# A change to a kernel

A Trainium2 kernel in raw Bass. Each change is traced through the code before it is run; then its result is given, and at the end why.

## The inputs

From the reference program:

~~~python
D_MODEL = 1024
BATCH = 1
SEQ = 512
DEPTH = 2
GRID_W = 64
CTX_LEN = 256
N_EVEN = (DEPTH + 1) // 2
N_ODD = DEPTH // 2
EPS = 1e-6
ML_HEADS = 4
ML_DK = 64
ML_DV = 128
ML_CHUNK = 64
SC_WIDTH = D_MODEL // 2
CONV_K = 3
HYB_SIZES = (ML_HEADS * ML_DK, ML_HEADS * ML_DK, ML_HEADS * ML_DV, ML_HEADS * ML_DV, 4 * ML_HEADS, SC_WIDTH, SC_WIDTH, SC_WIDTH)
HYB_IN = sum(HYB_SIZES)
HYB_OUT = ML_HEADS * ML_DV + SC_WIDTH
ATT_HEADS = 16
KV_HEADS = 4
HEAD_DIM = 64
ATT_IN = (ATT_HEADS + 2 * KV_HEADS) * HEAD_DIM
Q_BLOCK = 128
ROPE_THETA = 10000.0
MLP_HIDDEN = 4 * D_MODEL
DEPTH_2 = 1
CHUNK = 64
N_MEM = 256
SB_HEADS = 8
SB_HEAD_DIM = 64
SB_WIDTH = SB_HEADS * SB_HEAD_DIM
SB_BLOCK = 128
CONV_CH = 256
CONV_WIDTH = 31
SSM_CH = 256
SSM_GROUP = 16
SSM_GROUPS = SSM_CH // SSM_GROUP
SSM_STATE = 64
MIX_WIDTH = SB_WIDTH + CONV_CH + SSM_CH
IN_PROJ = 3 * SB_WIDTH + 2 * CONV_CH + SSM_CH
XA_HEADS = 4
XA_HEAD_DIM = D_MODEL // XA_HEADS
XA_WIDTH = XA_HEADS * XA_HEAD_DIM
def setup_inputs(seed=0):
    out = dict(first_inputs(seed))
    for name, value in second_inputs(seed + 1).items():
        if name != "x":
            out[name + "_2"] = value
    return out
def setup_inputs(seed=0):
    import zlib
    import numpy as np
    out = dict(_drawn_inputs(seed))
    spreads = {}
    factors = {'mlstm_norm_g': 6.261,
     'q_norm_g': 8.0,
     'k_norm_g': 8.0,
     'norm_mix_g_2': 6.666,
     'sb_q_norm_g_2': 8.0,
     'sb_k_norm_g_2': 8.0,
     'conv_dw_b_2': 7.826,
     'conv_ln_g_2': 8.0,
     'conv_ln_b_2': 8.0,
     'ssm_lam_re_2': 8.0,
     'ssm_lam_im_2': 3.111,
     'ssm_log_dt_2': 4.075,
     'ssm_b_re_2': 4.426,
     'ssm_b_im_2': 4.128,
     'ssm_c_re_2': 4.698,
     'ssm_c_im_2': 4.089,
     'branch_norm_g_2': 7.237,
     'norm_xa_g_2': 8.0,
     'norm_mem_g_2': 8.0,
     'xa_q_norm_g_2': 8.0,
     'xa_k_norm_g_2': 8.0,
     'norm_ffn_g_2': 8.0}
    for name, (base, spread) in spreads.items():
        noise = np.random.default_rng([zlib.crc32(name.encode()), seed]).standard_normal(out[name].shape)
        drawn = base * np.exp(spread * noise) if base else spread * noise
        out[name] = __import__('jax').numpy.asarray(drawn.astype(out[name].dtype))
    for name, factor in factors.items():
        out[name] = (out[name] * factor).astype(out[name].dtype)
    return out
~~~

## The kernel

This version passes the check below. Parts that the changes do not touch are left out, as marked.

~~~python
from contextlib import ExitStack
import numpy as np
import concourse.bass as bass
from concourse import mybir
F32 = mybir.dt.float32
F32R = mybir.dt.float32r
ALU = mybir.AluOpType
ACT = mybir.ActivationFunctionType
AX = mybir.AxisListType
P = 128
D = 1024
KC = D // P
# ... lines 13 to 15 left out
EPS = 1e-6
REG = {"c": (0, NCTX), "x": (NCTX, NT)}
# ... lines 18 to 21 left out
ATT_HEADS, KV_HEADS, HEAD_DIM = 16, 4, 64
# ... lines 23 to 39 left out
def column_numbers(spec):
# ... lines 41 to 44 left out
    numbers["total"] = at
    return numbers
PC = column_numbers([("ada_b", 96), ("n1g", 16), ("n2g", 16), ("conv_w", 12), ("mn_g", 4), ("gate_b", 4),
# ... lines 48 to 77 left out
def block_program(nc, wstream, adastream, xin, mem, cvec, pcols, consts, ropes, ssm_b, ssm_c, small, out):
    stack = ExitStack()
    with stack:
        sems = {}
        def S(name):
            if name not in sems:
                sems[name] = stack.enter_context(nc.semaphore(name))
            return sems[name]
# ... lines 86 to 106 left out
        PCT = sb("PCT", [P, PC["total"]])
# ... lines 108 to 133 left out
        PS = nc.alloc_psum_tensor("PS", [P, 8, 512], F32)
# ... lines 135 to 204 left out
        RN = tiny("RN", [P, 2, ML_HEADS])
        HS = sb("HS", [P, 6, ML_HEADS, ML_DV], offset=hb_at)
        DT = sb("DT", [P, 2, ML_HEADS, P], offset=hb_at + 12288)
        QW = sb("QW", [P, 2, 2, P], offset=hb_at + 16384)
        KW = sb("KW", [P, 2, ML_HEADS, 64], offset=hb_at + 18432)
        STATE = [sb("STATE0", [P, 2, 2 * (ML_DV + 1)], offset=hb_at + 20480),
                 sb("STATE1", [P, 2, 2 * (ML_DV + 1)], offset=arena + 67840)]
        JUNK = sb("JUNK", [P, ML_HEADS, P], offset=arena + 12288)
        SEL = [sb("SEL0", [100, ML_HEADS, 64], F32R, offset=rows_at + 1536),
               sb("SEL1", [100, ML_HEADS, 64], F32R, offset=hb_at + 22560)]
        CS = sb("CS", [P, 2, NX], offset=ada_at)
        QH = sb("QH", [P, KC, NX], F32R, offset=arena)
        QL = sb("QL", [P, KC, NX], F32R, offset=arena + 16384)
        QA = sb("QA", [P, KC, NX], offset=arena + 16384)
        KHL = sb("KHL", [P, KV_HEADS, NT], F32R, offset=arena + 32768)
        KH = sb("KH", [P, 2, NT], F32R, offset=arena + 63488)
        KL = sb("KL", [P, 2, NT], F32R, offset=cb_at)
        KA = sb("KA", [P, 2, NT], offset=cb_at)
        VH = sb("VH", [P, 6, KV_HEADS, P], F32R, offset=arena + 45056)
        VL = sb("VL", [P, 6, 256], F32R, offset=arena + 57344)
        VA = sb("VA", [P, 6, 256], offset=arena + 57344)
        R2 = sb("R2", [P, 2, NX], offset=ada_at + 4096)
        HT = sb("HT", [P, NX], offset=arena + 69632)
        def hsq(j, n):
            return X[:, 2 * (j % 2):2 * (j % 2) + n // NCTX, 0:NCTX]
        def hr(j, n):
            return X[:, 4 + 2 * (j % 2):4 + 2 * (j % 2) + n // NCTX, 0:NCTX]
        def spans(x):
            return x.rearrange("p (a n) -> p a n", n=NCTX)
        XR = sb("XR", [P, KC, NT], F32R, offset=base)
        HTL = sb("HTL", [P, NX], offset=ada_at + 6144)
        PH2 = sb("PH2", [P, 2, NT], F32R, offset=hb_at + 12288)
        PL2 = sb("PL2", [P, 2, NT], F32R, offset=hb_at + 18432)
        PA2 = sb("PA2", [P, 2, NT], offset=hb_at + 18432)
        PROBS = [(XR[:, 2 * i:2 * i + 2, 0:256], XR[:, 4 + 2 * i:6 + 2 * i, 0:256], X[:, 4 + 2 * i:6 + 2 * i, 0:256])
                 for i in range(2)]
        PROBS += [(PH2[:, :, 0:256], PL2[:, :, 0:256], PA2[:, :, 0:256])]
        QB = sb("QB", [P, 3, NX], F32R, offset=arena + 63488)
        QC = sb("QC", [P, 3, NX], F32R, offset=cb_at)
        RC = sb("RC", [P, NX], offset=cb_at + 6144)
        RD = sb("RD", [64, NX], offset=arena + 69632)
        SM = sb("SM", [P, ATT_HEADS * 4], F32R, offset=arena + 71680)
        IDR = sb("IDR", [P, P], F32R, offset=arena + 71936)
        def key_row(kv, kb):
            s = 3 * kv + kb // 2
            return H(s // 2)[:, s % 2, kb % 2 * P:(kb % 2 + 1) * P]
        def kv_of(n):
            return 2 * (n // 8) + n % 2
        def halves(x):
            return x.rearrange("p (a b) -> p a b", a=2)
        HJOBS = [(1 + c, r, KA[:, c, REG[r][0]:REG[r][1]], PC["kg"], r == "x") for c in range(2) for r in "xc"]
        HJOBS += [(3 + c, "x", QA[:, c, :], PC["qg"], True) for c in range(8)]
        HSPLIT = [(KH[:, c, REG[r][0]:REG[r][1]], KL[:, c, REG[r][0]:REG[r][1]]) for c in range(2) for r in "xc"]
# ... lines 258 to 263 stand in the diff
        SMALL = sb("SMALL", [P, 1536], offset=ada_at)
        PRM = sb("PRM", [P, 24, KC], offset=prm_at)
        KM = sb("KM", [P, KC, NCTX], offset=arena)
        VM = sb("VM", [P, 2, D], offset=arena + 8192)
        QS = sb("QS", [P, 4, NX], offset=arena + 16384)
        KS = sb("KS", [P, 4, NX], offset=arena + 24576)
        VS = sb("VS", [P, 4, NX], offset=arena + 32768)
        UU = sb("UU", [P, 2, NX], offset=arena + 40960)
        CY = sb("CY", [P, 2, NX], offset=arena + 45056)
        SQM = sb("SQM", [P, 2, NX], offset=arena + 24576)
        TB = sb("TB", [P, 4, NX], offset=arena + 28672)
        NTM = sb("NTM", [P, 3, NX], offset=arena + 53504)
        GT = sb("GT", [P, 2, NX], offset=arena + 36864)
        GR = sb("GR", [P, 2, NX], offset=arena + 67584)
        CH = sb("CH", [P, 2, NX + 32], offset=arena + 49152)
        YS = sb("YS", [P, 2, NX], offset=arena + 45056)
        SQ2 = sb("SQ2", [P, 2, NX], offset=arena + 53504)
        HR2 = sb("HR2", [P, 2, NX], offset=arena + 57600)
        HT2 = sb("HT2", [P, 2, NX], offset=arena + 61696)
        AB = sb("AB", [P, 2, 1280], offset=arena + 53504)
        SPB = sb("SPB", [P, 1280], offset=arena + 63744)
        TC = sb("TC", [P, KC, P], offset=cb_at)
        TS_ = sb("TS_", [P, KC, P], offset=cb_at + 4096)
        BT = sb("BT", [P, 2, KC, P], offset=ha_at + 8192)
        CC = sb("CC", [P, 2, KC, P], offset=ha_at + 16384)
        BX = sb("BX", [P, 2, 4, P], offset=arena + 68864)
        PX = sb("PX", [P, 2, KC, 64], offset=arena + 67840)
        DTM = sb("DTM", [P, 2, NX], offset=ha_at + 24576)
        IN = sb("IN", [P, 2, 2, NX], offset=ha_at + 28672)
        ZZ = sb("ZZ", [P, 2, NX], offset=ha_at + 38912)
        XX = sb("XX", [P, 2, NX], offset=ha_at + 43008)
        RSG = sb("RSG", [P, 3, NX], offset=arena + 61440)
        XQ = sb("XQ", [P, KC, NX], offset=arena + 16384)
        SQ3 = sb("SQ3", [P, 2, NX], offset=arena + 32768)
        HR3 = sb("HR3", [P, 2, NX], offset=arena + 36864)
        HT3 = sb("HT3", [P, 2, NX], offset=arena + 40960)
        XP = sb("XP", [P, 2, NCTX], offset=arena + 45056)
        XT = sb("XT", [P, 2, 2, NX], offset=arena + 49152)
        VB = sb("VB", [P, 2, NT], offset=arena + 61440)
        (R_DT, R_MAG, R_TH, R_COS, R_SIN, R_FR, R_FI, R_W0C, R_W7N, R_W7C, R_W7S, R_T0, R_T1, R_T2, R_T3, R_AR,
         R_AI) = range(17)
        def prm(i, c=None):
            return PRM[:, i, :] if c is None else PRM[:, i, c:c + 1]
        MIX_ORDER = [4, 5, 0, 1, 2, 3, 6, 7]
        MIX_GROUP = [0, 0, 1, 1, 1, 1, 2, 2]
        MIX_FIRST = [1, 0, 1, 0, 0, 0, 1, 0]
        MIX_LAST = [0, 1, 0, 0, 0, 1, 0, 1]
        MIX_FIRST, MIX_LAST = [bool(x) for x in MIX_FIRST], [bool(x) for x in MIX_LAST]
        MIX_DIM = [256, 512, 256]
        MIX_BANK = [4, 5, 7]
        GATE_BANK, VALUE_BANK = [7, 2], [0, 6]
        def mix_source(k):
            return CH[:, k, 0:NX] if k < 2 else QS[:, k - 2, :] if k < 6 else UU[:, k - 6, :]
        class Head:
            def __init__(self, name, jobs, sq, hr, ht):
                self.name, self.jobs, self.sq, self.hr, self.ht = name, jobs, sq, hr, ht
                self.first_square = [sum(len(j[1]) for j in jobs[:i]) for i in range(len(jobs) + 1)]
        jobs2 = [(i, [((QS if i < 4 else KS)[:, i % 4, :], PC["qs8"] if i < 4 else PC["sbkg"])], NX, C_BLK, HEAD_DIM)
# ... lines 322 to 349 left out
        def _(sp):
# ... lines 351 to 385 left out
            load(CS[:, :, :], ropes, "ropes_in")
# ... lines 387 to 435 left out
        def _(pool):
            def low(t, q=0):
                pool.wait_ge(S("w_hi"), q * 4 + t + 1)
                for half in (slice(0, TILE // 2), slice(TILE // 2, TILE)):
                    a = pool.tensor_tensor(HL[:, t % RING, 1, half], RAW[:, t % RAW_RING, half],
                                           HL[:, t % RING, 0, half].bitcast(F32), ALU.subtract)
# ... lines 442 to 461 left out
            for j, i in enumerate(CONV_ORDER):
                pool.wait_ge(S("conv_hi"), j + 1)
                pool.tensor_tensor(HB[:, i, 1, :], CO[:, i, :], HB[:, i, 0, :].bitcast(F32),
                                   ALU.subtract).then_inc(S("conv_lo"), 1)
            lows(25 + AHEAD, T_OUT1 + AHEAD)
            def head_low(j):
# ... lines 468 to 470 left out
                pool.tensor_tensor(lo, HJOBS[j][2], hi.bitcast(F32), ALU.subtract).then_inc(S("hn_low"), 1)
            head_low(6)
            for g in range(6 * ATT_HEADS):
# ... lines 474 to 477 left out
                pool.tensor_tensor(rest, full, high.bitcast(F32), ALU.subtract).then_inc(S("att_prob"), 1)
            lows(T_OUT1 + AHEAD, T_TURNS)
            linked = [0]
            def link(ins):
                linked[0] += 1
                ins.then_inc(S("pool_link"), 1)
                pool.wait_ge(S("pool_link"), linked[0])
# ... lines 485 to 494 left out
            def turn_sums(wide):
                c1, s1 = TC[:, :, wide:2 * wide], TS_[:, :, wide:2 * wide]
                tt(c1, c1, PX[:, 0, :, 0:wide], ALU.subtract)
# ... lines 498 to 501 left out
                tt(prm(R_W7C), prm(R_T0), prm(R_T1), ALU.subtract)
# ... lines 503 to 518 left out
        def _(pe):
# ... lines 520 to 619 left out
            def keep_clock(n, bk=4):
                for _ in range(n):
                    pe.matmul(PS[:, bk, 0:NCTX], const(C_ONE), CST[:, 0:2, :].rearrange("p n m -> p (n m)"), start=True, stop=True)
            def norm_sum(n, regions, squares=None):
# ... lines 624 to 629 left out
                if n != "0a":
                    keep_clock(2 if len(blocks) > 4 else 1)
# ... lines 632 to 636 left out
            def norm_spread(n, regions):
                if n != "0a":
                    keep_clock(2)
# ... lines 640 to 645 left out
                if n != "0a":
                    keep_clock(6 if n in ("0b", "1a") else 4)
# ... lines 648 to 780 left out
                if i == 8:
                    norm_spread("0a", "cx")
            for g in range(3):
                ada_columns(g)
            ready = norm_ready("0a")
            t = 0
            gemm_pair(t, "cx", H, ready=ready)
            for i in range(2, 5):
                gemm(t + i, "cx", H)
            t += 5
            gemm_banks(t, 4, (2, 3, 0, 1, 4, 5), (2, 3, 0, 1, 5, 6))
            t += 4
            for i in range(16):
                gemm(t, "cx", H)
                t += 1
                if i == 2:
                    key_turns()
                if i == 4:
                    row_turns()
            turn = mlstm()
            ready = None
            def mix0_ready(k):
                if k == 4 + CONV_ORDER[1]:
                    turn(4)
                if k == 0:
                    turn(5)
                if k < 4:
                    pe.wait_ge(S("mix0_lo"), 6)
                else:
                    pe.wait_ge(S("conv_lo"), CONV_ORDER.index(k - 4) + 1)
            gemm_pair(t, "cx", H, ready=mix0_ready, order=[4 + i for i in CONV_ORDER[:2]] + [0, 1, 2, 3] + [4 + i for i in CONV_ORDER[2:]])
            for j in range(2, 8):
                gemm(t + j, "cx", H)
            t += 8
            mlp(0, t, "cx")
            t += 64
            norm_sum("1a", "cx")
            norm_spread("1a", "cx")
            gemm_wide(t, 2, 256, range(6), (0, 1, 2, 3, 4, 7), ready=norm_ready("1a"))
            t += 2
            def head_sum(j):
                lo, hi = REG[HJOBS[j][1]]
                pe.wait_ge(S("hn_square"), j + 1)
                if j == 0:
                    pe.wait_ge(S("free_V"), freed_by["V"][t])
                if j >= 2:
                    pe.wait_ge(S("hn_scaled"), j - 1)
                pe.matmul(spans(PS[:, 5 + 2 * (j % 2), 0:hi - lo]), const(C_BLK), hsq(j, hi - lo),
                          start=True, stop=True).then_inc(S("hn_sum"), 1)
            for i in range(1, SLOTS + 1):
                if i < SLOTS:
                    gemm(t, ["c", "x"] if i < 3 else "x", H)
                    t += 1
# ... lines 834 to 840 stand in the diff
            pe.wait_ge(S("act_once"), ACT_ONCE["att_fixed"])
            def rows_read(v):
                if v >= 0 and v % 5 == 4:
                    pe.wait_ge(S("att_shift"), v // 5 + 1)
                elif v >= 0:
                    pe.wait_ge(S("att_max"), 4 * (v // 5) + v % 5 + 1)
            def att_rows(n, b):
                v = 5 * n + b
                if b == 0:
                    pe.wait_ge(S(f"q_in{n % 3}"), 48 * (n // 3 + 1))
                rows_read(v - 2)
                for bk, lo, hi in ((0, 0, 512), (1, 512, NT)):
                    mm = pe.matmul(PS[:, 2 * (v % 2) + bk, 0:hi - lo], QB[:, n % 3, b * P:(b + 1) * P],
                                   KHL[:, kv_of(n), lo:hi], start=True, stop=True)
                mm.then_inc(S("att_rows"), 1)
            def att_turn(n):
                pe.wait_ge(S("att_max"), 4 * n + 4)
                for b in range(4):
                    mm = pe.matmul(PS[0:1, 2 * (n % 2), b * P:(b + 1) * P], SM[:, 4 * n + b:4 * n + b + 1],
                                   IDR[:, :], start=True, stop=True)
                mm.then_inc(S("att_turn"), 1)
            def att_scores(n, kb):
                g, kv = 6 * n + kb, kv_of(n)
                if g >= 2:
                    pe.wait_ge(S("att_exp"), g - 1)
                dst = PS[:, 4 + g % 2, :]
                pe.matmul(dst, KHL[:, kv, kb * P:(kb + 1) * P], QB[:, n % 3, :], start=True, stop=False)
                if kb == 0:
                    pe.wait_ge(S("att_shift"), n + 1)
                pe.matmul(dst, key_row(kv, kb), QC[:, n % 3, :], start=False, stop=True).then_inc(S("att_scores"), 1)
            def att_values(g):
                n, kb = g // 6, g % 6
                kv = kv_of(n)
                high, rest, _ = PROBS[g % 3]
                if kb == 0 and n >= 2:
                    pe.wait_ge(S("att_out"), n - 1)
                dst = halves(PS[:, 6 + n % 2, :])
                pe.wait_ge(S("att_ph"), g + 1)
                pe.matmul(dst, VH[:, kb, kv, :], high, start=(kb == 0), stop=False)
                pe.matmul(halves(PS[0:64, 6 + n % 2, :]), VL[:, kb, 64 * kv:64 * kv + 64], high,
                          start=False, stop=(kb == 5), skip_group_check=True)
                pe.wait_ge(S("att_prob"), g + 1)
                pe.matmul(dst, VH[:, kb, kv, :], rest, start=False, stop=(kb == 5)).then_inc(S("att_values"), 1)
            for b in range(4):
                att_rows(0, b)
            att_turn(0)
            for b in range(2):
                att_rows(1, b)
            for g in range(6 * ATT_HEADS):
                n, kb = g // 6, g % 6
                att_scores(n, kb)
                if g >= 3:
                    att_values(g - 3)
# ... lines 894 to 1126 left out
        def _(act):
            def high(t, q=0):
# ... lines 1129 to 1133 left out
                act.activation(HL[:, t % RING, 0, :], RAW[:, t % RAW_RING, :], ACT.Copy).then_inc(S("w_hi"), 1)
# ... lines 1135 to 1137 left out
            def evac(t, regions, dst, func=ACT.Copy, scale=1.0, sem="free_A"):
# ... lines 1139 to 1147 left out
            def rsqrt(parts, n, sem):
                for r, total in parts:
                    a = act.activation(r, total, ACT.Ln, scale=1.0 / n, bias=EPSC[:, 0:1])
# ... lines 1151 to 1158 left out
            def norm_high(n, k, regions, bias):
                act.wait_ge(S("norm_scaled"), of_norm(n, "scaled", k + 1))
                for r in regions:
# ... lines 1162 to 1164 left out
                    a = act.activation(H(k)[:, 0, lo:hi], norm_buffer(k)[:, lo:hi], ACT.Identity if bias else ACT.Copy, **f)
# ... lines 1166 to 1209 left out
            act.activation(CB[:, :, :], PS[:, 0:4, :].rearrange("p (v b) n -> p v (b n)", v=2),
                           ACT.Copy).then_inc(S("c_rows_read"), 1)
            norm_root("0a", "cx")
            for g in range(3):
# ... lines 1214 to 1216 left out
                act.activation(ROW[:, g * ADA_ROWS * P:(g + 1) * ADA_ROWS * P], PS[0:2, ROW_BANK[g], :],
                               ACT.Copy).then_inc(S("act_once"), 1)
# ... lines 1219 to 1229 left out
            for i in range(4):
# ... lines 1231 to 1240 left out
                if i == 2:
                    act.wait_ge(S("gate_rows"), 2)
                    act.activation(A8[0:36, :], RA[:, :], ACT.Copy).then_inc(S("row_hi"), 1)
                if i == 3:
                    act.wait_ge(S("dve_once"), ONCE["v_ones"])
                    for j, (b, bk) in enumerate(((2, 2), (3, 3), (0, 0), (1, 1), (4, 5), (5, 6))):
# ... lines 1247 to 1250 left out
                        a = act.activation(V1[:, b, :, 0:ML_DV], by_head(PS[:, bk, :]), ACT.Copy)
                    a.then_inc(S("free_V"), 4)
            for i in range(4):
# ... lines 1254 to 1259 left out
                if i == 0:
# ... lines 1261 to 1263 left out
                    for j in range(3):
                        a = act.activation(KTOK[:, 2 * j:2 * j + 2, :, :].rearrange("p b h n -> p (b h n)"), PS[:, 4 + j, :], ACT.Copy)
                    a.then_inc(S("act_once"), 1)
                if i == 1:
# ... lines 1268 to 1271 left out
                    act.activation(RHO[:, :, :, :], PS[:, 7, 96:120].rearrange("p (d c b) -> p d c b", d=2, c=2),
                                   ACT.Copy).then_inc(S("act_once"), 1)
                    act.wait_ge(S("gate_rows"), 4)
                    act.activation(M8[0:36, :], RM[:, :], ACT.Copy).then_inc(S("row_hi"), 1)
                    act.activation(RA[:, :], RA[:, :], ACT.Exp).then_inc(S("act_once"), 1)
                if i == 2:
                    act.wait_ge(S("gate_rows"), 5)
                    act.wait_ge(S("act_once"), ACT_ONCE["row_exp"])
                    act.activation(E8[0:36, :], RA[:, :], ACT.Copy).then_inc(S("row_hi"), 1)
                if i == 3:
                    act.wait_ge(S("gate_rows"), 6)
                    act.activation(NIDR[:, :], const(C_ID), ACT.Copy, scale=-1.0)
                    act.activation(SEL[0][:, :, :], T8[0:100, 0, :].unsqueeze(2).to_broadcast([100, ML_HEADS, 64]), ACT.Copy)
                    for d in range(2):
                        a = act.activation(MASKR[:, d, :], const(C_MF if d == 0 else C_MB), ACT.Copy)
# ... lines 1287 to 1296 left out
            def first_half(n):
                d, b = ML_STEPS[n]
                act.wait_ge(S("inverse"), n + 1)
                for h in range(ML_HEADS):
                    a = act.activation(HS[:, b, h, :], numerators()[:, h // 2, h % 2, 0:ML_DV], ACT.Copy,
# ... lines 1302 to 1315 left out
                act.wait_ge(S("h_rsqrt"), 2 * i + 1)
                act.activation(RT[:, i % 2, :], RT[:, i % 2, :], ACT.Exp, scale=-0.5).then_inc(S("h_rsqrt"), 1)
            def high_h(i):
                b = ML_STEPS[DONE[i]][1]
                act.wait_ge(S("h_out"), i + 1)
                act.activation(HA[:, :, 0, tok(b)], HS[:, b, :, :], ACT.Copy).then_inc(S("h_hi"), 1)
            def high_conv(i):
                act.activation(HB[:, i, 0, :], CO[:, i, :], ACT.Copy).then_inc(S("conv_hi"), 1)
            act.wait_ge(S("tile_done"), 25)
            for s in range(N_ML + 3):
                if s < N_ML:
                    decays(s)
                if s == 0:
                    act.activation(SEL[1][:, :, :], T8[0:100, 1, :].unsqueeze(2).to_broadcast([100, ML_HEADS, 64]),
                                   ACT.Copy).then_inc(S("act_once"), 1)
                if 1 <= s <= N_ML and not SECOND[s - 1]:
                    first_half(s - 1)
                if s == N_ML:
                    act.wait_ge(S("summed"), N_ML)
                    act.wait_ge(S("state_new"), states_until(N_ML))
                    for i in CONV_ORDER[:2]:
                        high_conv(i)
                if s - 1 in DONE:
                    squares(DONE.index(s - 1))
                if s - 3 in DONE:
                    high_h(DONE.index(s - 3))
            act.wait_ge(S("mix0_lo"), 6)
            for i in CONV_ORDER[2:]:
                high_conv(i)
            t = 25
            for i in range(8):
                tile(t)
                square("0b", i, 0, NT, "x_new", of_norm("0a", "x_new", i + 1))
                t += 1
            norm_root("0b", "cx")
            norm("0b", "cx", shift((0, 3)))
            mlp(0, t, "cx", "1a")
            t += 64
            norm_root("1a", "cx")
            norm("1a", "cx", shift((1, 0)))
            tile(t)
            tile(t + 1)
            t += 2
            def head_rsqrt(j):
                lo, hi = REG[HJOBS[j][1]]
                act.wait_ge(S("hn_sum"), j + 1)
                if j >= 2:
                    act.wait_ge(S("hn_scaled"), j - 1)
                r = hr(j, hi - lo)
                rsqrt([(r, spans(PS[:, 5 + 2 * (j % 2), 0:hi - lo]))], HEAD_DIM, "hn_rsqrt")
                act.wait_ge(S("hn_rsqrt"), 3 * j + 1)
                act.activation(r, r, ACT.Exp, scale=-0.5).then_inc(S("hn_rsqrt"), 1)
                act.wait_ge(S("hn_rsqrt"), 3 * j + 2)
# ... lines 1369 to 1374 stand in the diff
                               ACT.Copy).then_inc(S("act_once"), 1)
            def fixed_keys(k):
                act.activation(H(k)[64:P, :, 0:256], const(C_ID)[64:P, 64:65].unsqueeze(1).to_broadcast([64, 2, 256]), ACT.Copy)
            def fixed_queries():
                act.activation(IDR[:, :], const(C_ID), ACT.Copy)
                act.wait_ge(S("k_in"), 16 * 5 * KV_HEADS)
                act.activation(QC[64:P, :, :], const(C_ID)[64:P, 0:1].unsqueeze(1).to_broadcast([64, 3, NX]),
                               ACT.Copy).then_inc(S("act_once"), 1)
            def head_high(j):
                act.wait_ge(S("hn_ready"), j + 1)
                act.activation(HSPLIT[j][0], HJOBS[j][2], ACT.Copy).then_inc(S("hn_high"), 1)
            for i in range(1, SLOTS + 2):
                if i < SLOTS:
                    tile(t)
                    for j, (slot, r, dst, g, _) in enumerate(HJOBS):
                        if slot != i:
                            continue
                        src = bank(t % 2, r)
                        if j >= 2:
                            act.wait_ge(S("hn_sum"), j - 1)
                        act.activation(dst, src, ACT.Copy, scale=pc(g))
                        a = act.activation(hsq(j, dst.shape[-1]), spans(src), ACT.Square)
                        a.then_inc(S("hn_square"), 1)
                    act.wait_ge(S("hn_square"), sum(x[0] <= i for x in HJOBS))
                    act.sem_inc(S("free_A"), 1)
                    t += 1
                for j, job in enumerate(HJOBS):
                    if job[0] == i - 1:
                        head_rsqrt(j)
                if i == 1:
                    values_high()
                if 4 <= i < 10:
                    fixed_keys(i - 4)
                for j, job in enumerate(HJOBS[:-1]):
                    if job[0] == i - 3:
                        head_high(j)
                if i == SLOTS:
                    fixed_queries()
            def att_exp(g):
                high, _, full = PROBS[g % 3]
                act.wait_ge(S("att_scores"), g + 1)
                if g >= 3:
                    act.wait_ge(S("att_values"), g - 2)
                act.activation(full, halves(PS[:, 4 + g % 2, :]), ACT.Exp, scale=HEAD_DIM ** -0.5).then_inc(S("att_exp"), 1)
                act.wait_ge(S("att_exp"), g + 1)
                act.activation(high, full, ACT.Copy).then_inc(S("att_ph"), 1)
            def att_high(c):
                act.wait_ge(S("att_out"), 2 * c + 2)
                act.activation(H(c)[:, 0, NCTX:NT], RC[:, :], ACT.Copy).then_inc(S("att_high"), 1)
            for g in range(6 * ATT_HEADS):
                att_exp(g)
                n = g // 6
                if g % 6 == 3 and n == LATE_HIGH:
                    head_high(len(HJOBS) - 1)
# ... lines 1429 to 1441 left out
            def head_evac(hd, t, s, reg="x"):
# ... lines 1443 to 1449 left out
                act.activation(dst, bank(t % 2, reg), ACT.Copy, scale=pc(g))
# ... lines 1451 to 1453 left out
            def heads_rsqrt(hd, j):
# ... lines 1455 to 1458 left out
                rsqrt([(hd.hr[:, j % 2, 0:n], PS[:, 5 + 2 * (j % 2), 0:n])], dim, hd.name + "_rsqrt")
                act.wait_ge(S(hd.name + "_rsqrt"), (3 if hd is HEADS2 else 2) * j + 1)
                act.activation(hd.hr[:, j % 2, 0:n], hd.hr[:, j % 2, 0:n], ACT.Exp,
                               scale=-0.5).then_inc(S(hd.name + "_rsqrt"), 1)
                if hd is HEADS2:
                    act.wait_ge(S(hd.name + "_rsqrt"), 3 * j + 2)
                    act.activation(hd.ht[:, j % 2, 0:n], hd.hr[:, j % 2, 0:n], ACT.Square).then_inc(S(hd.name + "_rsqrt"), 1)
            norm_root("2a", "x")
            norm("2a", "x", None)
            for i in range(2):
                tile(t)
                act.activation(UU[:, i, :], bank(t % 2, "x"), ACT.Copy).then_inc(S("free_A"), 1)
# ... lines 1471 to 1478 left out
            for i in range(17):
# ... lines 1480 to 1483 left out
                else:
# ... lines 1485 to 1487 left out
                    for b in range(4):
# ... lines 1489 to 1492 left out
                        a = act.activation(VS[:, b, :], PS[:, b, :], ACT.Copy)
# ... lines 1494 to 1521 left out
            for g in range(4):
                act.wait_ge(S("bt_done"), g + 1)
                act.activation(BT[:, g // 2, 4 * (g % 2):4 * (g % 2) + 4, :],
                               PS[:, 4 + g % 2, :].rearrange("p (c n) -> p c n", n=P), ACT.Copy).then_inc(S("bt_ready"), 1)
# ... lines 1526 to 1565 left out
            def mix_high(k):
                act.wait_ge(S("mix_scaled"), k + 1)
                act.activation(H(MIX_ORDER[k])[:, 0, NCTX:NT], TB[:, k % 4, :], ACT.Copy).then_inc(S("mix_hi"), 1)
# ... lines 1569 to 1608 left out
            def xa_turned(n):
# ... lines 1610 to 1613 left out
                act.activation(XT[:, h % 2, :, b * P:(b + 1) * P], PS[:, 2 + n % 2, 0:NCTX].rearrange("p (k q) -> p k q", k=2),
                               ACT.Copy).then_inc(S("xa_turned"), 1)
            def xa_high(h):
                act.wait_ge(S("xa_values"), h + 1)
                for dc in range(2):
                    act.activation(H(2 * h + dc)[:, 0, NCTX:NT], PS[:, 4 + 2 * (h % 2) + dc, :],
                                   ACT.Copy).then_inc(S("xa_high"), 1)
# ... lines 1621 to 1643 left out
            def group(t, q, n, before):
                for j in range(n):
# ... lines 1646 to 1649 left out
                    act.activation(T2[:, j % 2, x], src, ACT.Copy)
# ... lines 1651 to 1653 left out
                    act.activation(HID[:, j, 0, x], VB[:, j % 2, x], ACT.Copy).then_inc(S("hid_hi"), 1)
# ... lines 1655 to 1661 left out
        def _(dve):
            linked = [0]
            def link(ins):
                linked[0] += 1
                ins.then_inc(S("dve_link"), 1)
                dve.wait_ge(S("dve_link"), linked[0])
            def newton(parts, n):
                for r, total, t in parts:
# ... lines 1670 to 1672 left out
            def newton_squared(parts, n):
                for r, total, t in parts:
                    a = dve.scalar_tensor_tensor(t, total, n * EPS, t, ALU.add, ALU.mult)
                link(a)
                for r, total, t in parts:
                    a = dve.scalar_tensor_tensor(r, t, 3.0 * n, r, ALU.subtract, ALU.mult)
                link(a)
            def refined(out, a, r, n):
                return dve.scalar_tensor_tensor(out, a, -0.5 / n, r, ALU.mult, ALU.mult)
# ... lines 1682 to 1689 left out
            def norm_root(n, regions):
# ... lines 1691 to 1695 left out
                link(dve.scalar_tensor_tensor(t, PS[:, 5, b], D * EPS, t, ALU.add, ALU.mult))
                dve.scalar_tensor_tensor(r, t, 3.0 * D, r, ALU.subtract, ALU.mult).then_inc(S("norm_root"), 1)
# ... lines 1698 to 1706 left out
            def norm_low(n, k, regions, bias):
                dve.wait_ge(S("norm_hi"), of_norm(n, "hi", k + 1))
                for r in regions:
                    lo, hi = REG[r]
                    high = H(k)[:, 0, lo:hi].bitcast(F32)
                    if bias:
                        a = dve.scalar_tensor_tensor(H(k)[:, 1, lo:hi], norm_buffer(k)[:, lo:hi], bias(k, "xc".index(r)),
                                                     high, ALU.add, ALU.subtract)
                    else:
                        a = dve.tensor_tensor(H(k)[:, 1, lo:hi], norm_buffer(k)[:, lo:hi], high, ALU.subtract)
# ... lines 1717 to 1751 left out
            def mlp(layer, t0, regions, next_norm):
                lo, hi = span(regions)
                free0 = freed_by["V"][t0]
                def quarter(q):
                    def low(j):
                        dve.wait_ge(S("hid_v"), q * 8 + 32 * layer + j + 1)
                        dve.wait_ge(S("hid_hi"), q * 8 + 32 * layer + j + 1)
                        dve.tensor_tensor(HID[:, j, 1, lo:hi], T2[:, j % 2, lo:hi],
                                          HID[:, j, 0, lo:hi].bitcast(F32), ALU.subtract).then_inc(S("hid_ready"), 1)
# ... lines 1761 to 1832 left out
            dve.memset(EPSC[:, :], EPS).then_inc(S("dve_once"), 1)
# ... lines 1834 to 1844 left out
            link(ts(prm(R_T3), prm(R_T3), 12582912.0, None, ALU.subtract, ALU.bypass))
# ... lines 1846 to 1857 left out
            ts(prm(R_AR), prm(R_AR), 1.0, None, ALU.subtract, ALU.bypass)
# ... lines 1859 to 1867 left out
            link(tt(prm(R_FI), prm(R_FI), prm(R_T3), ALU.subtract))
# ... lines 1869 to 1911 left out
            link(dve.scalar_tensor_tensor(RM[:, :], RM[:, :], 0.0, RB[:, :], ALU.min, ALU.subtract))
# ... lines 1913 to 1927 left out
            dve.tensor_tensor(RA[:, :], RA[:, :], RB[:, :], ALU.subtract).then_inc(S("gate_rows"), 1)
# ... lines 1929 to 1939 left out
            dve.tensor_tensor(RHOW[:, :], MU[:, 0, :], MU[:, 1, :], ALU.subtract)
# ... lines 1941 to 1943 left out
            link(dve.tensor_tensor(A8[64:100, :], RA[:, :], A8[0:36, :].bitcast(F32), ALU.subtract))
            dve.tensor_tensor(blocks(RA[:, :]), blocks(RA[:, :]), MU[:, 1, :].unsqueeze(2).to_broadcast([36, 6, P]),
                              ALU.subtract).then_inc(S("gate_rows"), 1)
            for i in range(4):
# ... lines 1948 to 1971 left out
                if i == 1:
                    dve.wait_ge(S("act_once"), ACT_ONCE["cols_read"])
                    dve.tensor_tensor(blocks(RA[:, :]), MU[:, 0, :].unsqueeze(2).to_broadcast([36, 6, P]), blocks(RM[:, :]),
                                      ALU.subtract).then_inc(S("gate_rows"), 1)
                    dve.wait_ge(S("row_hi"), 2)
                    dve.tensor_tensor(M8[64:100, :], RM[:, :], M8[0:36, :].bitcast(F32),
                                      ALU.subtract).then_inc(S("gate_rows"), 1)
                if i == 2:
                    dve.wait_ge(S("row_hi"), 3)
                    dve.tensor_tensor(E8[64:100, :], RA[:, :], E8[0:36, :].bitcast(F32),
                                      ALU.subtract).then_inc(S("gate_rows"), 1)
# ... lines 1983 to 2035 left out
                                  ALU.mult).then_inc(S("h_norm"), 1)
            def gated(i):
                b = ML_STEPS[DONE[i]][1]
                dve.wait_ge(S("h_turn"), i + 1)
                dve.tensor_tensor(HS[:, b, :, :], by_head(PS[:, TURN_BANK[i], :]), OG[:, :, tok(b)], ALU.mult).then_inc(S("h_out"), 1)
            def low_h(i):
                b = ML_STEPS[DONE[i]][1]
                dve.wait_ge(S("h_hi"), i + 1)
                dve.tensor_tensor(HA[:, :, 1, tok(b)], HS[:, b, :, :], HA[:, :, 0, tok(b)].bitcast(F32),
                                  ALU.subtract).then_inc(S("mix0_lo"), 1)
            dve.wait_ge(S("tile_done"), 25)
            dve.wait_ge(S("ada_done"), 2 * (40 - ADA_PE))
            for d in range(2):
                a = dve.memset(STATE[d][:, :, :], 0.0)
            link(a)
            for s in range(N_ML + 3):
                if s < N_ML:
                    weights(s)
                if s == 2:
                    out_gate(3)
                if 1 <= s <= N_ML:
                    inverse(s - 1)
                    if SECOND[s - 1]:
                        second_half(s - 1)
                    state(s - 1)
                if s - 2 in DONE:
                    normed(DONE.index(s - 2))
                if s - 3 in DONE:
                    gated(DONE.index(s - 3))
                    low_h(DONE.index(s - 3))
            modulation(0, ADA_FIRST, 40)
            t = 25
            residual_tiles(t, "cx", (0, 2), "0a", "0b")
            gains(0, 4, PC["n2g"])
            norm_root("0b", "cx")
            norm("0b", "cx", shift((0, 3)))
            for i in (46, 47):
                ada(i)
            modulation(0, 40, ADA_CHUNKS)
            t += 8
            mlp(0, t, "cx", "1a")
            t += 64
            modulation(1, 0, ADA_CHUNKS)
            gains(1, 1, PC["n1g"] + KC)
            norm_root("1a", "cx")
            norm("1a", "cx", shift((1, 0)))
            dve.wait_ge(S("tile_done"), t + 2)
            for i, bk in enumerate((0, 1, 2, 3, 4, 7)):
                a = dve.tensor_copy(VA[:, i, :], PS[:, bk, 0:256])
            a.then_inc(S("free_V"), 2)
            t += 2
            dve.wait_ge(S("ropes_in"), 16)
            def head_scale(j):
# ... lines 2089 to 2107 stand in the diff
                if part == 0:
                    link(dve.stream_shuffle(HTL[:, :], dst, SWAP))
                elif part == 1:
                    link(dve.tensor_tensor(HTL[:, :], HTL[:, :], CS[:, 1, :], ALU.mult))
                elif part == 2:
                    link(dve.tensor_tensor(dst, dst, CS[:, 0, :], ALU.mult))
                else:
                    dve.tensor_tensor(dst, dst, HTL[:, :], ALU.add).then_inc(S("hn_ready"), 1)
            def head_low(j):
                dve.wait_ge(S("hn_high"), j + 1)
                hi, lo = HSPLIT[j]
                dve.tensor_tensor(lo, HJOBS[j][2], hi.bitcast(F32), ALU.subtract).then_inc(S("hn_low"), 1)
            va, vl = (v[:, :, :].rearrange("p b (k d) -> p b k d", d=64) for v in (VA, VL))
            dve.wait_ge(S("act_once"), ACT_ONCE["v_high"])
            dve.tensor_tensor(vl, va, VH[:, :, :, 0:64].bitcast(F32), ALU.subtract).then_inc(S("dve_once"), 1)
            n_jobs = len(HJOBS)
            for i in range(n_jobs):
                head_scale(i)
                if i:
                    head_rope(i - 1)
                    dve.sem_inc(S("hn_ready"), 1)
                if 3 <= i < 9:
                    head_low(i - 3)
            dve.wait_ge(S("act_once"), ACT_ONCE["att_fixed"])
            def att_max(n, b):
                u = 4 * n + b
                dve.wait_ge(S("att_rows"), u + 1)
                at_ = 2 * ((5 * n + b) % 2)
                src = PS[:, at_:at_ + 2, :].rearrange("p b n -> p (b n)")[:, 0:NT]
                dve.reduce_max(SM[:, u:u + 1], src, AX.X).then_inc(S("att_max"), 1)
            def att_shift(n):
                dve.wait_ge(S("att_turn"), n + 1)
                if n >= 3:
                    dve.wait_ge(S("att_scores"), 6 * (n - 2))
                dve.tensor_scalar(QC[64:65, n % 3, :], PS[0:1, 2 * (n % 2), :], -1.0, None,
                                  ALU.mult).then_inc(S("att_shift"), 1)
            def att_out(n):
                p = slice(64 * (n % 2), 64 * (n % 2) + 64)
                dve.wait_ge(S("att_values"), 6 * n + 6)
                if n:
                    dve.wait_ge(S("att_out"), n)
                link(dve.reciprocal(RD[:, :], PS[64:P, 6 + n % 2, :]))
                dve.tensor_tensor(RC[p, :], PS[0:64, 6 + n % 2, :], RD[:, :], ALU.mult).then_inc(S("att_out"), 1)
            def att_low(c):
                dve.wait_ge(S("att_high"), c + 1)
                dve.tensor_tensor(H(c)[:, 1, NCTX:NT], RC[:, :], H(c)[:, 0, NCTX:NT].bitcast(F32),
                                  ALU.subtract).then_inc(S("att_low"), 1)
                dve.wait_ge(S("att_low"), c + 1)
            for b in range(4):
                att_max(0, b)
            att_shift(0)
            for b in range(2):
                att_max(1, b)
            for n in range(ATT_HEADS):
# ... lines 2162 to 2172 left out
                if n in LATE_ROPE:
                    dve.wait_ge(S("att_out"), n)
                    rope_part(len(HJOBS) - 1, LATE_ROPE.index(n))
# ... lines 2176 to 2187 left out
            def heads_scale(hd, j):
                _, parts, n, _, dim = hd.jobs[j]
                parts_of = [(hd.hr[:, j % 2, 0:n], PS[:, 5 + 2 * (j % 2), 0:n], hd.ht[:, j % 2, 0:n])]
# ... lines 2191 to 2196 left out
                for dst, _ in parts:
                    a = refined(dst, dst, hd.hr[:, j % 2, 0:n], dim)
# ... lines 2199 to 2219 left out
            def discretize(g):
# ... lines 2221 to 2230 left out
                dve.tensor_tensor(b[0], b[0], BX[:, 0], ALU.subtract)
# ... lines 2232 to 2273 left out
            for c in range(2):
                a = refined(CY[:, c, :], CY[:, c, :], HT2[:, 0, :], 256)
# ... lines 2276 to 2297 left out
            def turn_in(c):
# ... lines 2299 to 2304 left out
                link(dve.tensor_tensor(into[:, 1], into[:, 1], DTM[:, 0, :], ALU.subtract))
            def state(c):
# ... lines 2307 to 2309 left out
                for s in range(4):
# ... lines 2311 to 2315 left out
                    if s < 3:
                        zr, zi = (ZZ[:, i, (s + 1) * P - 1:(s + 1) * P] for i in range(2))
                        done(re)
                        turned = mark(dve.tensor_scalar(prm(R_T0)[:, 0:2], PRM[:, R_W7C:R_W7C + 2, c], zr, None, ALU.mult))
                        done(turned)
# ... lines 2321 to 2328 left out
                dve.tensor_tensor(XX[:, 0, :], XX[:, 0, :], DTM[:, 1, :], ALU.subtract)
                dve.scalar_tensor_tensor(XX[:, 1, :], XX[:, 1, :], -1.0, DTM[:, 0, :], ALU.mult,
                                         ALU.subtract).then_inc(S("states"), 1)
# ... lines 2332 to 2357 left out
            def mix_root(g):
                n = MIX_DIM[g]
                dve.wait_ge(S("mix_rsqrt"), 3 * g + 3)
                link(dve.scalar_tensor_tensor(NTM[:, g, :], PS[:, MIX_BANK[g], :], n * EPS, NTM[:, g, :], ALU.add, ALU.mult))
                link(dve.scalar_tensor_tensor(RSG[:, g, :], NTM[:, g, :], 3.0 * n, RSG[:, g, :], ALU.subtract, ALU.mult))
# ... lines 2363 to 2368 left out
            def mix_low(k):
                m = MIX_ORDER[k]
                dve.wait_ge(S("mix_hi"), k + 1)
                dve.tensor_tensor(H(m)[:, 1, NCTX:NT], TB[:, k % 4, :], H(m)[:, 0, NCTX:NT].bitcast(F32),
                                  ALU.subtract).then_inc(S("mix_lo"), 1)
            def gate(c):
                dve.wait_ge(S("glu_exp"), 3 * c + 3)
                link(dve.scalar_tensor_tensor(GT[:, c, :], GT[:, c, :], 1.0, GR[:, c, :], ALU.add, ALU.mult))
                link(dve.scalar_tensor_tensor(GR[:, c, :], GT[:, c, :], 2.0, GR[:, c, :], ALU.subtract, ALU.mult))
# ... lines 2378 to 2416 left out
            def last_head(part):
                r, total, sq = HR3[:, 1, :], PS[:, 7, :], HT3[:, 0, :]
# ... lines 2419 to 2421 left out
                elif part == 1:
                    link(dve.scalar_tensor_tensor(sq, total, 256 * EPS, sq, ALU.add, ALU.mult))
                elif part == 2:
                    link(dve.scalar_tensor_tensor(r, sq, 3.0 * 256, r, ALU.subtract, ALU.mult))
                elif part == 3:
                    link(refined(XQ[:, 6, :], XQ[:, 6, :], r, 256))
                else:
                    refined(XQ[:, 7, :], XQ[:, 7, :], r, 256).then_inc(S("hq_scaled"), 1)
# ... lines 2430 to 2439 left out
            def xa_low(h):
                for dc in range(2):
                    k = 2 * h + dc
                    dve.wait_ge(S("xa_high"), k + 1)
                    dve.tensor_tensor(H(k)[:, 1, NCTX:NT], PS[:, 4 + 2 * (h % 2) + dc, :],
                                      H(k)[:, 0, NCTX:NT].bitcast(F32), ALU.subtract).then_inc(S("xa_low"), 1)
# ... lines 2446 to 2461 left out
            def group(t, q, n, before):
                def low(j):
                    dve.wait_ge(S("hid_hi"), q * 8 + 64 + before + j + 1)
                    dve.tensor_tensor(HID[:, j, 1, x], VB[:, j % 2, x], HID[:, j, 0, x].bitcast(F32),
                                      ALU.subtract).then_inc(S("hid_ready"), 1)
# ... lines 2467 to 2547 left out
def parameter_columns(x):
    c = np.zeros((P, PC["total"]), np.float32)
# ... lines 2550 to 2594 left out
def rope_tables():
    half = HEAD_DIM // 2
# ... lines 2597 to 2599 left out
    d = np.arange(P) % HEAD_DIM
# ... lines 2601 to 2633 left out
~~~

## The check

Each version is built for the chip and then run in the instruction-level simulator with its race detector on. The run must end, and the outputs must be finite and agree with the reference within bounds. A version can fail by a data race, a semaphore race, a deadlock, NaN or inf, wrong values, a read of memory that it has not written, or a refusal by the build. The simulator fills memory that was never written with NaN and refuses most reads of bytes that still belong to an earlier tile. The race detector takes semaphore waits and drains, with what follows from them, as order. Queue order serves between TensorE's matmuls and transposes, except in the row-tile case below; on another engine it does not order a compute instruction's write after an earlier compute instruction's read, whatever the distance. It also counts as data races, when nothing orders them, two engines on one PSUM bank and 32-partition quadrant, reads included; two matmuls from different row tiles of one tiling mode into one bank and quadrant; and two Pool instructions in which different Q7 cores both read or both write the same 16 partitions, the cores being counted from each operand's start partition. A wait on an engine's compute instruction covers its earlier compute instructions. Most reads of SBUF or PSUM bytes last written under another tensor's name are refused, padding included.

## Change 1, to the kernel above

~~~diff
--- before.py
+++ after.py
@@ -258,6 +258,7 @@
         HSPLIT += [(QH[:, c, :], QL[:, c, :]) for c in range(8)]
         ROPED = [sum(x[4] for x in HJOBS[:j]) for j in range(len(HJOBS) + 1)]
         SLOTS = 11
+        ROPE_BANK, ROPE_SUM = [4, 6], 2
         LATE_ROPE = [1, 3, 5, 7]
         LATE_HIGH = 8
         LATE_LOW = [1, 3, 5, 7, 9]
@@ -834,7 +835,7 @@
                 for j, job in enumerate(HJOBS):
                     if job[0] == i - 1:
                         head_sum(j)
-            keep_clock(20)
+            keep_clock(20, 0)
             pe.wait_ge(S("hn_scaled"), len(HJOBS))
             pe.wait_ge(S("dve_once"), ONCE["v_split"])
             pe.wait_ge(S("k_in"), 16 * 5 * KV_HEADS)
@@ -1369,6 +1370,9 @@
                 act.activation(spans(R2[:, j % 2, 0:hi - lo]), r, ACT.Square).then_inc(S("hn_rsqrt"), 1)
             def values_high():
                 act.wait_ge(S("free_V"), freed_by["V"][T_OUT1 - 10])
+                act.wait_ge(S("ropes_in"), 16)
+                for i in range(2):
+                    act.activation(PS[:, ROPE_BANK[i], :], CS[:, i, :], ACT.Copy)
                 act.activation(VH[:, :, :, 64:P], const(C_ONE)[:, 0:64].unsqueeze(1).unsqueeze(1).to_broadcast([P, 6, KV_HEADS, 64]),
                                ACT.Copy)
                 act.activation(VH[:, :, :, 0:64], VA[:, :, :].rearrange("p b (k d) -> p b k d", d=64),
@@ -2089,19 +2093,19 @@
                 _, r, dst, _, _ = HJOBS[j]
                 n = dst.shape[-1]
                 dve.wait_ge(S("hn_rsqrt"), 3 * j + 3)
-                r, t2 = hr(j, n), spans(R2[:, j % 2, 0:n])
-                link(dve.scalar_tensor_tensor(t2, spans(PS[:, 5 + 2 * (j % 2), 0:n]), HEAD_DIM * EPS, t2, ALU.add, ALU.mult))
-                link(dve.scalar_tensor_tensor(r, t2, 3.0 * HEAD_DIM, r, ALU.subtract, ALU.mult))
-                refined(spans(dst), spans(dst), r, HEAD_DIM).then_inc(S("hn_scaled"), 1)
+                r, t2, total = hr(j, n), spans(R2[:, j % 2, 0:n]), spans(PS[:, 5 + 2 * (j % 2), 0:n])
+                link(dve.scalar_tensor_tensor(total, total, HEAD_DIM * EPS, t2, ALU.add, ALU.mult))
+                link(dve.scalar_tensor_tensor(total, total, 3.0 * HEAD_DIM, r, ALU.subtract, ALU.mult))
+                refined(spans(dst), spans(dst), total, HEAD_DIM).then_inc(S("hn_scaled"), 1)
             def head_rope(j):
                 _, r, dst, _, rope = HJOBS[j]
                 if not rope:
                     return
                 dve.wait_ge(S("hn_scaled"), j + 1)
                 link(dve.stream_shuffle(HT[:, :], dst, SWAP))
-                dve.tensor_tensor(HT[:, :], HT[:, :], CS[:, 1, :], ALU.mult)
-                link(dve.tensor_tensor(dst, dst, CS[:, 0, :], ALU.mult))
-                dve.tensor_tensor(dst, dst, HT[:, :], ALU.add).then_inc(S("hn_roped"), 1)
+                link(dve.tensor_tensor(PS[:, ROPE_SUM, :], HT[:, :], PS[:, ROPE_BANK[1], :], ALU.mult))
+                link(dve.tensor_tensor(dst, dst, PS[:, ROPE_BANK[0], :], ALU.mult))
+                dve.tensor_tensor(dst, dst, PS[:, ROPE_SUM, :], ALU.add).then_inc(S("hn_roped"), 1)
                 dve.wait_ge(S("hn_roped"), ROPED[j] + 1)
             def rope_part(j, part):
                 dst = HJOBS[j][2]
~~~

### Trace

1. Diff hunks, in order.
 - Constants: `ROPE_BANK = [4, 6]` and `ROPE_SUM = 2`.
 - TensorE: `keep_clock(20)` on bank 4 becomes `keep_clock(20, 0)` on bank 0.
 - ScalarE, `values_high`: adds a wait on `ropes_in` and two full-bank copies, CS[:, 0] to bank 4 and CS[:, 1] to bank 6.
 - VectorE, `head_scale`: the two Newton intermediates now go into `total`, the sum bank 5 or 7, instead of R2 and `hr`.
 - VectorE, `head_rope`: the tables are read from banks 4 and 6. The sine product goes into bank 2, and the final add reads bank 2.

2. Are the operands legal? The Trainium skill's PSUM page allows a VectorE instruction one tensor input from PSUM and 4-byte writes.
 - `scalar_tensor_tensor(total, total, ..., t2)` has one PSUM input and R2 in SBUF. The second one pairs `total` with `r` in SBUF.
 - `refined(spans(dst), spans(dst), total, ...)` has `dst` in SBUF.
 - The three rope operations pair HT or `dst` with one bank each.
 - Everything is F32, and 512 columns fill exactly one 2 KiB bank. All are legal.

3. Are the table banks free when ScalarE writes them? The values GEMM used banks (0, 1, 2, 3, 4, 7). VectorE reads them into VA and then does `a.then_inc(S("free_V"), 2)`. `values_high` first waits for `free_V`, and that closes bank 4. Bank 6 is in neither the values list nor the head sums (5 and 7). The tile bank map is left out, so bank 6's last user cannot be read directly. CS is ready by `act.wait_ge(S("ropes_in"), 16)`, with one load incrementing it.

4. Does VectorE see the tables? Before its job loop it runs `dve.wait_ge(S("act_once"), ACT_ONCE["v_high"])`. That increment is on the last ScalarE instruction of `values_high`, later than both table copies, so it covers them.

5. `head_scale(j)`, trips 0, 1 and 11. The wait `hn_rsqrt >= 3*j+3` is 3, 6 and 36. ScalarE's Ln read of the sum comes before the increment to 3j+1, so it is over before VectorE overwrites `total`. Links separate the first and second writes and the use. TensorE rewrites the same bank for j+2 only after `hn_scaled >= j+1`: `head_sum` for job J waits for J-1. That increment is on `refined`, the last reader of `total`. No job needs the sum again.

6. `head_rope` within VectorE. The product into bank 2 is linked before the add reads it. The next shuffle into HT and the next bank 2 write follow `dve.wait_ge(S("hn_roped"), ROPED[j] + 1)`. The in-place multiply of `dst` is linked too. `rope_part` still uses CS in SBUF and HTL, which the change leaves alone.

7. Bank 2 against the tiles. `bank(t % 2, r)` is left out, so the map cannot be proved from the printed lines. The first tile after values has t = 25 + 8 + 64 + 2 = 99, and "c" is computed only in slots 1 and 2. If bank 2 held "c" of odd tiles, ScalarE would have read tile 99 before `hn_rsqrt` reaches 6, and `head_rope(0)` runs after `head_scale(1)`. Whether "x" tiles touch bank 2 stays open.

8. `keep_clock(20, 0)`. The last `head_sum` waits for `hn_square >= 12`, so ScalarE has read the final tile whichever bank it sits in. The VA reads are covered by the `free_V` wait at j == 0. Bank 0 is next written by TensorE itself in `att_rows(0, 0)`. No conflict arises.

9. Who next writes bank 2 after the heads? `att_rows(n, b)` has v = 5n + b and writes banks 2*(v%2) and 2*(v%2)+1:
 - v = 0: banks 0 and 1.
 - v = 1: banks 2 and 3, all 128 partitions.
 `rows_read(v - 2)` with v = 1 passes -1, so it waits for nothing. Is VectorE finished with bank 2 by then?

10. The end of the VectorE loop, with n_jobs = 4 + 8 = 12:
 - i = 10: `head_scale(10)` gives `hn_scaled` = 11, then `head_rope(9)`, then `hn_ready` = 10.
 - i = 11: `head_scale(11)` gives `hn_scaled` = 12, and only then `head_rope(10)` runs: shuffle, product into bank 2, multiply by bank 4, add reading bank 2, then `hn_ready` = 11.
 TensorE's gate is `pe.wait_ge(S("hn_scaled"), len(HJOBS))`, which is 12. It is met before `head_rope(10)` touches bank 2.

11. Does another TensorE wait cover it?
 - `dve_once` at `v_split` is incremented before the job loop.
 - `att_fixed` comes from `fixed_queries` at ScalarE's i = 11. Preceding it there is `head_high` for slot 8, which is job 9 and needs `hn_ready >= 10`. Job 10 (slot 9) is handled at i = 12, after that increment.
 - `k_in` carries keys, jobs 0 to 3. `q_in0` at 48 carries the first query head; the sync lines issuing it are left out, but its data does not need job 10.
 - The first `att_max` wait is in `att_turn(0)`, after `att_rows(0, 1)`.
 None of the printed waits orders `head_rope(10)` before the v = 1 matmuls. Before the change, rope used only SBUF, so this wait was enough.

12. Banks 4 and 6 at the same boundary. `att_scores(0, 0)` writes bank 4 after `att_turn(0)`, which waits for `att_max >= 4`. Those increments follow `head_rope(10)` on VectorE, and a wait on a compute instruction covers the engine's earlier compute instructions. Bank 6 is written later still. These two banks are ordered.

13. Weighing. The fault met is TensorE writing bank 2 in `att_rows(0, 1)` while `head_rope(10)` on VectorE may still write or read bank 2. The skill's PSUM page makes two engines on one bank and quadrant a collision, and here the same bytes can be overwritten too. The twenty clock matmuls give time but no order. A detector that goes by waits should report it before any value is compared. The main remaining doubt is a wait in the left-out sync lines. The forecast is a data race on PSUM bank 2.

Verdict before the run: it fails with a data race (chance of passing: 10 in 100).

### Result

The version failed with a data race.

~~~text
PsumBankConflict: PSUM bank conflict (core 0): DVE WRITE(PS) and the earlier PE WRITE(PS) both use PSUM bank 2, partitions 0-31, and nothing orders them: the earlier instruction is PE instruction #5551 and engine DVE is only synchronized with PE instructions through #5528.
Prior Instruction I-7695 :  PE Matmult out=[dt.float32@PS_set+1024:[[4096, 128], [1, 512]]] in=[dt.float32r@KHL_115_set:[[3072, 128], [1, 512]], dt.float32r@QB_129_set+128:[[1536, 128], [1, 128]]] start_tensor_calc=True stop_tensor_calc=True tile_size=(128, 128) tile_position=(0, 0) 
Current Instruction I-19356 : DVE TensorTensor wait:S[dve_link]>=156 out=[dt.float32@PS_set+1024:[[4096, 128], [1, 512]]] in=[dt.float32@HT_123_set:[[512, 128], [1, 512]], dt.float32@PS_set+3072:[[4096, 128], [1, 512]]] op=AluOpType.mult  update:S[dve_link]++1
~~~

## Trying a fix

Step 10 found it: PE #5551 is the bank 2 matmul of `att_rows(0, 1)`, I-19356 the sine product of `head_rope(10)`; #5528 is likely the last `head_sum`. TensorE must wait for that rope's last reader; `hn_roped` counts it, `ROPED[11]` = 2 + 7 = 9.

~~~diff
--- before.py
+++ after.py
@@ -838,4 +838,5 @@
             keep_clock(20, 0)
             pe.wait_ge(S("hn_scaled"), len(HJOBS))
+            pe.wait_ge(S("hn_roped"), ROPED[len(HJOBS) - 1])
             pe.wait_ge(S("dve_once"), ONCE["v_split"])
             pe.wait_ge(S("k_in"), 16 * 5 * KV_HEADS)
~~~

The ninth `hn_roped` increment sits on the add that reads bank 2 last, so every attention matmul follows it. Job 11 is roped later through `rope_part`, which increments `hn_ready`; a count of 10 would hang, 9 is reached. `head_rope(10)` waits for nothing that TensorE does after the new wait, so no cycle arises. Steps 11 and 12 order banks 4 and 6. A left-out line or a hidden later fault remains the risk. Chance of passing: 90 in 100.

The patched version passed the check.

The run confirms that waiting for `hn_roped` >= 9 orders bank 2 and ends; the patched version was not run on a chip. The patch cures the fault and keeps the change whole. It gives up overlap of `att_rows(0, 0)`, on banks 0 and 1, with `head_rope(10)`. "Steps 11 and 12 order banks 4 and 6" is half false: step 12 orders them, step 11 only finds bank 2 uncovered. The numbers fit #5528 as the last `head_sum`: 20 clock matmuls, two of `att_rows(0, 0)` and the first of `att_rows(0, 1)` make the 23 from #5528 to #5551, if separate waits are not numbered.

## Why change 1 failed

The deciding rule, in the check and the message, is that two engines on one PSUM bank and quadrant need an order. Before the change the rope kept its tables and product in SBUF, so a gate on the scaling alone was enough for PSUM. The Trainium skill's PSUM page adds that the hardware does not arbitrate: overlapping accesses raise an error and lose or corrupt data. A chip is therefore exposed to harm when the timing meets (not run).

The trace in hindsight. The forecast was right. Step 10 decided it, with step 9 supplying the unguarded bank 2 write. Step 11 is false in "The first `att_max` wait is in `att_turn(0)`": `att_rows(0, 2)` has v = 2, and `rows_read(0)` waits for `att_max` >= 1. That wait still follows `att_rows(0, 1)`, so the finding stands. The message settles step 13's doubt about the left-out sync lines. Steps 3 and 7 left the tile bank map open for banks 6 and 2. The patched version keeps both uses, so the check finds no fault there.

To carry over. When scratch moves from SBUF to a PSUM bank that TensorE uses in the next phase, check that some chain of waits orders VectorE's last use of that bank before TensorE's first write there, since a loop running one stage behind can touch it after the awaited increment. The wait need not stand at the phase's entry: banks 4 and 6 were ordered by the later `att_max` wait.
